# A change to a kernel

A Trainium2 kernel in raw Bass. Each change is traced through the code before it is run; then its result is given, and at the end why.

## The inputs

From the reference program:

~~~python
D_MODEL = 1024
BATCH = 1
SEQ = 512
DEPTH = 2
N_MIXERS = 2
N_POOL_LAYERS = (DEPTH + 1) // 2
N_ATTN_LAYERS = DEPTH // 2
POOL_WINDOWS = (2, 4, 8, 16)
N_POOL_GROUPS = len(POOL_WINDOWS)
POOL_GC = D_MODEL // N_POOL_GROUPS
HEAD_DIM = 64
N_HEADS = D_MODEL // HEAD_DIM
N_KV_HEADS = 4
N_GROUPS = N_HEADS // N_KV_HEADS
WINDOW = 128
BLOCK = 128
QKV_DIM = (N_HEADS + 2 * N_KV_HEADS) * HEAD_DIM
D_FF = 2816
CONV_W = 3
RMS_EPS = 1e-6
DEPTH_2 = 1
N_MIXERS_2 = 4
D_FF_2 = 4 * D_MODEL
CONV_KERNEL = 31
SHORT_CONV = 3
FOX_HEADS = 16
FOX_HEAD_DIM = D_MODEL // FOX_HEADS
Q_BLOCK = 128
GLA_HEADS = 4
GLA_DK = D_MODEL // 2
GLA_DV = D_MODEL
GLA_DK_HEAD = GLA_DK // GLA_HEADS
GLA_DV_HEAD = GLA_DV // GLA_HEADS
GLA_GATE_RANK = 16
GLA_TAU = 16.0
GLA_CHUNK = 64
_drawn_inputs = setup_inputs
def setup_inputs(seed=0):
    out = dict(first_inputs(seed))
    for name, value in second_inputs(seed + 1).items():
        if name != "x":
            out[name + "_2"] = value
    return out
def setup_inputs(seed=0):
    import zlib
    import numpy as np
    out = dict(_drawn_inputs(seed))
    spreads = {}
    factors = {'attn_b_qkv': 3.691,
     'attn_sinks': 3.156,
     'ffn_conv_b': 3.04,
     'a_b_in_2': 4.511,
     'a_ln_b_2': 5.132,
     'a_b_out_2': 3.093}
    for name, (base, spread) in spreads.items():
        noise = np.random.default_rng([zlib.crc32(name.encode()), seed]).standard_normal(out[name].shape)
        drawn = base * np.exp(spread * noise) if base else spread * noise
        out[name] = jnp.asarray(drawn.astype(out[name].dtype))
    for name, factor in factors.items():
        out[name] = (out[name] * factor).astype(out[name].dtype)
    return out
~~~

## The kernel

This version passes the check below. Parts that the changes do not touch are left out, as marked.

~~~python
from contextlib import ExitStack
import numpy as np
import concourse.bass as bass
from concourse import mybir
F32 = mybir.dt.float32
F32R = mybir.dt.float32r
ALU = mybir.AluOpType
ACT = mybir.ActivationFunctionType
AX_X = mybir.AxisListType.X
P = 128
D = 1024
T = 512
C = D // P
NBLK = T // P
EPS = 1e-6
WINDOWS = (2, 4, 8, 16)
PAD = max(WINDOWS)
HEADS, KV, HD = 16, 4, 64
REP = HEADS // KV
FF_PAIRS = 2816 // P
FF_PARTS = (8, 8, 6)
MLP_PARTS = (8, 8, 8, 8)
TAPS = 31
PE_TAPS = (8, 7, 6, 6, 6, 6, 11, 12)
DIAGS = 3
POOL_TAPS = (11, 11, 11, 11, 11, 11, 10, 5)
LATE_TAPS = (4, 5, 6, 6, 6, 6, 1, 0)
PARTS = 6
SLOTS = 4
AHEAD = 3
KT = 8
MASKED = -1.0e30
OVERLAY = 17584
MIX_STEPS = 16
VEC_PARTS = [("pool_b", C), ("pool_scale", C), ("g_mix0", C), ("g_mix1", C), ("g_ffn0", C), ("g_ffn1", C),
             ("g_final", C), ("g_mix2", C), ("g_mlp2", C), ("b_qkv", 12), ("b_in", 2 * C), ("conv_b", C),
             ("ln_g", C), ("ln_b", C), ("b_out", C), ("sinks", HEADS), ("glu", 2 * FF_PAIRS * 8),
             ("conv_w", C * TAPS)]
VEC = {}
_at = 0
for _name, _n in VEC_PARTS:
    VEC[_name] = _at
    _at += _n
VEC_COLS = _at
CST_DIST, CST_INV, CST_ID = 0, 2 * P, 2 * P + PAD
CST_COLS = CST_ID + P
SLOPE = [float(np.float32(2.0 ** (-8.0 / HEADS * (h + 1)))) for h in range(HEADS)]
QKV_ORDER = (8, 10, 0, 1, 2, 3, 9, 11, 4, 5, 6, 7)
FIRST_UNITS = 6
STEPS = [(pr, n, ih) for pr in range(2) for n in range(NBLK) for ih in range(2)]
QKV_SLOT_TILES, WO_SLOT_TILES = 7, 8
WO_SLOT = 7
WO_HALVES = [(kh, th, c) for kh in range(2) for th in range(2) for c in range(C)]
SPLIT_SLOT = {0: (9,), 1: (10,), 2: (11,), 4: (12,), 5: (13,), 6: (14,), 7: (15,), 12: (16,), 13: (17,), 14: (18,), 15: (19,)}
QKV_EVICT_SLOT = {1: 6, 3: 8}
QKV_EVICT_EARLY = {3: 7, 5: 9, 6: 10, 7: 11}
QKV_OUT_SLOT = {2: 6, 3: 7, 4: 8, 5: 9, 6: 10, 7: 11}
V1_SLOT = 4
HALF_SLOT = 16
class Phase:
    def __init__(self, name, weights, units, tiles, unit, chain):
        self.name, self.weights, self.units, self.tiles = name, weights, units, tiles
        self.unit, self.chain = unit, chain
        self.end_chain = chain + (2 * units if name == "pool" else units)
def plan(w):
    phases, unit, chain = {}, 0, 0
    def add(name, weights, units, tiles):
        nonlocal unit, chain
        phases[name] = ph = Phase(name, weights, units, tiles, unit, chain)
        unit, chain = unit + units, ph.end_chain
    def add_mlp(kind, parts, per_part):
        order = [("up", 0)]
        for q in range(1, len(parts)):
            order += [("up", q), ("down", q - 1)]
        order.append(("down", len(parts) - 1))
        for what, q in order:
            if what == "up":
                add(f"{kind}_up{q}", w[f"{kind}_up{q}"], per_part * parts[q], C)
            else:
                add(f"{kind}_down{q}", w[f"{kind}_down{q}"], C, parts[q])
# ... lines 81 to 89 left out
def row(t, c):
    if isinstance(c, int):
        return t[:, c, :]
    return t[:, bass.ds(c, 1), :].rearrange("p o n -> p (o n)")
def col(t, e):
    return t[:, e:e + 1] if isinstance(e, int) else t[:, bass.ds(e, 1)]
def run(eng, step, n, peel_first=False, peel_last=False):
    lo, hi = int(peel_first), n - int(peel_last)
    if peel_first:
        step(0)
    if hi - lo == 1:
        step(lo)
    elif hi > lo:
        with eng.Fori(lo, hi) as i:
            step(i)
    if peel_last:
        step(n - 1)
def build(nc, xT, vec_in, cst_in, w_in, out):
    ph, UNITS, CHAINS = plan(w_in)
    order = list(ph.values())
    with ExitStack() as ctx:
        def sb(name, shape, dt=F32, scope=ctx):
            return scope.enter_context(nc.sbuf_tensor(name, shape, dt))
        def sem(name):
            return ctx.enter_context(nc.semaphore(name))
# ... lines 115 to 130 left out
        with ExitStack() as own:
            ohi = sb("ohi", [P, C, T], F32R, own)
        with ExitStack() as own:
            qkvT = sb("qkvT", [P, 12, T], F32, own)
            olo = sb("olo", [P, C, T], F32R, own)
            vt = sb("vt", [P, NBLK, 2, P], F32, own)
            prob = sb("prob", [P, 3, REP, 2 * P], F32, own)
            pT = sb("pT", [P, 2, 2, REP * P], F32, own)
            stat = sb("stat", [P, 6, NBLK * KV, REP], F32, own)
        with ExitStack() as own:
            ylo = sb("ylo", [P, C, T], F32R, own)
            yhi = sb("yhi", [P, C, T], F32R, own)
        with ExitStack() as own:
            hv = sb("hv", [P, C, T], F32, own)
            hc = sb("hc", [P, 2, TAPS - 1 + T], F32, own)
            dg = sb("dg", [P, DIAGS, max(PE_TAPS) * P], F32, own)
            tapped = sb("tapped", [P, PARTS, T], F32, own)
        sb("overlay", [P, OVERLAY])
        res = sb("res", [P, C, T])
        raw = sb("raw", [P, SLOTS, KT * P])
        vec = sb("vec", [P, VEC_COLS])
        cst = sb("cst", [P, CST_COLS])
        ones = sb("ones", [P, P])
        eps = sb("eps", [P, 5])
        gfm = sb("gfm", [P, C])
        pbs = sb("pbs", [P, C])
        q_scale = sb("q_scale", [P, C])
        r1 = sb("r1", [P, T])
        rms = sb("rms", [P, T])
        rinv = sb("rinv", [P, T])
# ... lines 161 to 163 left out
        tmp = sb("tmp", [P, 4, T])
        gate = sb("gate", [P, 2, T])
        prod = sb("prod", [P, 2, T])
        bank = [ctx.enter_context(nc.psum_tensor(f"bank{b}", [P, T], F32)) for b in range(8)]
        acc = bank[0:4]
# ... lines 169 to 177 left out
        chain_done = sem("chain_done")
        acc_free = sem("acc_free")
# ... lines 180 to 214 left out
        pT_done = sem("pT_done")
        pT_ready = sem("pT_ready")
        pv_done = sem("pv_done")
        p_scaled = sem("p_scaled")
        o_hi = sem("o_hi")
        o_lo = sem("o_lo")
        x2_ready = sem("x2_ready")
        sig_ready = sem("sig_ready")
        hc_ready = sem("hc_ready")
        diag_ready = sem("diag_ready")
        conv_done = sem("conv_done")
        tapped_ready = sem("tapped_ready")
        tapped_steps = sem("tapped_steps")
        tap_steps = sem("tap_steps")
        late_steps = sem("late_steps")
        hv_ready = sem("hv_ready")
        mean_done = sem("mean_done")
        xc_ready = sem("xc_ready")
        xcsq_ready = sem("xcsq_ready")
# ... lines 234 to 241 left out
        ident = cst[:, CST_ID:CST_ID + P]
        def v(name, e=0):
            return col(vec, VEC[name] + e)
        qb, qs = pbs, q_scale
        dist = cst[:, CST_DIST:CST_DIST + 2 * P]
        def o_at(t, s):
            pr, n, ih = STEPS[s]
            return t[:, 4 * pr:4 * pr + 4, n * P:(n + 1) * P].rearrange("p (h i) q -> p h i q", h=2)[:, :, ih, :]
        def wo_unit_end(j):
            return WO_HALVES[j][1] == 1 and WO_HALVES[j][2] % 2 == 1
        def wo_ends(j):
            return sum(wo_unit_end(i) for i in range(j + 1))
        def wait_wo_evicted(eng, j):
            if wo_unit_end(j):
                eng.wait_ge(acc_free, ph["wo"].chain + wo_ends(j))
            else:
                eng.wait_ge(wo_free, j + 1 - wo_ends(j))
        def square_of(c):
            return sq[:, c] if c < 2 else tmp[:, c - 2] if c < 6 else gate[:, c - 6]
        on = slice(PAD, PAD + P + PAD)
        NORMS = ["pool", "ffn0", "qkv", "ffn1", "ain", "mlp"]
        GAIN = {"pool": "g_mix0", "ffn0": "g_ffn0", "qkv": "g_mix1", "ffn1": "g_ffn1", "mlp": "g_mlp2"}
        X = {"ffn0": 0, "qkv": C, "ffn1": 2 * C, "ain": 4 * C, "mlp": 5 * C}
        SS = {"ffn0": 1, "qkv": 10, "ffn1": 19, "ain": 36, "mlp": 36 + 17}
        SQ = {"ffn0": 0, "qkv": 8, "ffn1": 16, "ain": 32, "mlp": 48}
        ND = {"ffn0": 0, "qkv": 1, "ffn1": 2, "ain": 3, "mlp": 5}
        RR = {"pool": 0, "ffn0": 1, "qkv": 2, "ffn1": 3, "ain": 4, "mlp": 7}
        pair0, act0 = {}, {}
        pairs = acts = 0
# ... lines 271 to 278 left out
        def used(unit):
            return 2 * unit + 2 if isinstance(unit, int) and unit < 4 else unit + 5
        def loads(base, i, k):
            return 16 * (i + (base + k) // SLOTS + 1)
        block = ctx.enter_context(nc.Block())
        @block.sync
        def _(sp):
            def load(p, i, k):
                unit = p.unit + SLOTS * i + k
                if isinstance(unit, int) and unit < SLOTS:
                    free, at = None, unit - p.unit
                elif isinstance(i, int):
                    free, at = unit - SLOTS + 1, SLOTS * i + k
                else:
                    free, at = sp.snap(unit - SLOTS + 1), sp.snap(SLOTS * i + k)
                if free is None and k:
                    sp.wait_ge(x_in[k], 16)
                src = p.weights[at] if isinstance(at, int) else \
                    p.weights[bass.ds(at, 1)].rearrange("o p n -> p (o n)")
                if free is not None:
                    sp.wait_ge(lo_done, free)
                sp.dma_start(raw[:, k, 0:p.tiles * P], src).then_inc(w_loaded[k], 16)
            def load_qkv(p, e):
                sp.wait_ge(lo_done, p.unit + e - SLOTS + 1)
                sp.dma_start(raw[:, e % SLOTS, :], p.weights[QKV_ORDER[e]]).then_inc(w_loaded[e % SLOTS], 16)
            def load_wo(p, e):
                kh, c = e // SLOTS, 2 * (e % SLOTS)
                sp.wait_ge(lo_done, p.unit + e - SLOTS + 1)
                sp.dma_start(raw[:, e % SLOTS, :].rearrange("p (c n) -> p c n", c=2),
                             p.weights[c:c + 2, :, 4 * kh * P:4 * (kh + 1) * P].rearrange("c p n -> p c n"))\
                    .then_inc(w_loaded[e % SLOTS], 16)
            for p in order:
                if p.name in ("qkv", "wo"):
                    for e in range(p.units):
                        (load_qkv if p.name == "qkv" else load_wo)(p, e)
                else:
                    run(sp, lambda i: [load(p, i, k) for k in range(SLOTS)], p.units // SLOTS)
            last = ph["mlp_down3"]
            for c in range(C):
                sp.wait_ge(acc_free, last.chain + c + 1)
                sp.dma_start(out[:, c, :], res[:, c, :]).then_inc(stored, 16)
            sp.wait_ge(stored, 16 * C)
        @block.gpsimd
        def _(pool):
            pool.wait_ge(setup, 1)
            pool.wait_ge(cst_loaded, 16)
            nc.gpsimd.tensor_copy(near[:, 0, PAD:PAD + P], ident).then_inc(near_steps, 1)
            for g in range(4):
                pool.wait_ge(near_steps, g + 2)
# ... lines 328 to 330 left out
            def add_squares(name):
                per = 2 if name == "ain" else 1
                for n in range(per * C):
                    which, buf = (n % 2, n % 2) if name == "ain" else (0, n % 2)
                    pool.wait_ge(sq_ready, SQ[name] + n + 1)
                    pool.wait_ge(ssum_ready, SS[name] + n + 1)
                    nc.gpsimd.tensor_tensor(ssum[:, which, :], ssum[:, which, :], sq[:, buf, :], ALU.add)\
                        .then_inc(ssum_ready, 1)
            add_squares("ffn0")
            add_squares("qkv")
            for s in range(len(STEPS)):
# ... lines 342 to 344 left out
                nc.gpsimd.tensor_tensor(a, a, stat[:, 5, s, :].rearrange("p (i o) -> p i o", o=1)
                                        .broadcast_to([P, REP, 2 * P - k0]), ALU.mult).then_inc(p_scaled, 1)
            for m in range(2 * C):
                at = slice(m // C * 2 * P, (m // C + 1) * 2 * P)
# ... lines 349 to 370 left out
        def _(pe):
            def three(out_, hi, lo, mh, ml, first, last):
                nc.tensor.matmul(out_, hi, mh, start=first, stop=False)
                nc.tensor.matmul(out_, hi, ml, start=False, stop=False)
                return nc.tensor.matmul(out_, lo, mh, start=False, stop=last)
            def chain(p, i, k, hi, lo):
                chain_no = p.chain + SLOTS * i + k
                pe.wait_ge(lo_done, p.unit + SLOTS * i + k + 1)
                pe.wait_ge(acc_free, chain_no - 3)
                for t in range(p.tiles):
                    w = slice(t * P, (t + 1) * P)
                    mm = three(acc[k][:], whi[:, k, w], wlo[:, k, w], hi[:, t, :], lo[:, t, :],
                               t == 0, t == p.tiles - 1)
                mm.then_inc(chain_done, 1)
            def first_chains(name, norm_name, n=2):
                p = ph[name]
# ... lines 387 to 400 left out
            def sum_features(name, which=0):
                adds = 17 if name in ("ain", "ffn1") else 9
                pe.wait_ge(ssum_ready, SS[name] + adds)
                if which == 0:
                    pe.wait_ge(rms_ready, RR[name])
                nc.tensor.matmul(norm[which][:], ones[:], ssum[:, which, :], start=True, stop=True)\
                    .then_inc(norm_done, 1)
            def project(name, first, peel_last=False):
                p = ph[name]
                def step(i):
                    peeled = first is not None and isinstance(i, int) and i == 0
                    n = 2 if peeled else 0
                    if peeled:
                        first_chains(name, first, n)
                    for k in range(n, SLOTS):
                        chain(p, i, k, xh, xl)
                run(pe, step, p.units // SLOTS - int(peel_last), peel_first=first is not None)
            def down(name, buf, acts_before):
                p = ph[name]
                pe.wait_ge(act_lo, acts_before + p.tiles)
                run(pe, lambda i: [chain(p, i, k, ahi[:, buf], alo[:, buf]) for k in range(SLOTS)],
                    C // SLOTS)
            def feed_forward(kind, parts):
                for q in range(len(parts)):
                    project(f"{kind}_up{q}", kind if q == 0 else None)
                    if q:
                        down(f"{kind}_down{q - 1}", (q - 1) % 2, act0[f"{kind}_up{q - 1}"])
                q = len(parts) - 1
                down(f"{kind}_down{q}", q % 2, act0[f"{kind}_up{q}"])
# ... lines 430 to 443 left out
            def token_sums(g):
                pe.wait_ge(pair_summed, g + 1)
                for b in range(NBLK):
                    mm = nc.tensor.matmul(norm[0][:, 0:NBLK], square_of(2 * g)[:, b * P:(b + 1) * P], pick[:, b, :],
                                          start=(g == 0 and b == 0), stop=(g == 3 and b == NBLK - 1))
                if g == 3:
                    mm.then_inc(sqsum_done, 1)
# ... lines 451 to 480 left out
            def keys(n):
                return P if n == 0 else 0
# ... lines 483 to 496 left out
            def transposes(s):
                n = STEPS[s][1]
                pe.wait_ge(p_scaled, s + 1)
                if s >= 1:
                    pe.wait_ge(pT_ready, s)
                for b in range(keys(n) // P, 2):
                    for j in range(REP):
                        mm = nc.tensor.transpose(bank[4 + b][:, j * P:(j + 1) * P],
                                                 prob[:, s % 3, j, b * P:(b + 1) * P], ident)
                mm.then_inc(pT_done, 1)
# ... lines 507 to 521 left out
            def value_transposes(pr):
                pe.wait_ge(qkv_ready, 8 if pr else 2)
                if pr:
                    pe.wait_ge(v_ready, 1)
                for n in range(NBLK):
                    mm = nc.tensor.transpose(bank[7][:, n * P:(n + 1) * P],
                                             qkvT[:, 10 + pr, n * P:(n + 1) * P], ident)
                mm.then_inc(vT_done, 1)
            def qkv_tile(x):
                u, t = FIRST_UNITS + x // C, x % C
                k, w = u % SLOTS, slice(t * P, (t + 1) * P)
                if t == 0:
                    pe.wait_ge(lo_done, p.unit + u + 1)
                    pe.wait_ge(acc_free, p.chain + u - 1)
                mm = three(acc[u % 2][:], whi[:, k, w], wlo[:, k, w], xh[:, t, :], xl[:, t, :], t == 0, t == C - 1)
                if t == C - 1:
                    mm.then_inc(chain_done, 1)
            def wo_tile(x):
                j, t = x // 4, x % 4
# ... lines 541 to 546 left out
                if t == 0:
                    pe.wait_ge(lo_done, unit + 1)
                    pe.wait_ge(o_lo, 8 * kh + 4 * th + 4)
                    if j < 2:
                        pe.wait_ge(acc_free, wo.chain - 1 + j)
                    elif last_pass and c in (2, 3):
                        pe.wait_ge(biased, REP * len(STEPS))
                    else:
                        wait_wo_evicted(pe, j - 4 if last_pass and c >= 4 else j - 2)
                mm = three(at[:, 0:2 * P], whi[:, k, w], wlo[:, k, w], ohi[:, 4 * kh + t, tok_],
                           olo[:, 4 * kh + t, tok_], t == 0, t == 3)
                if t == 3:
                    mm.then_inc(chain_done if wo_unit_end(j) else wo_done, 1)
            qkv_left, wo_left = iter(range(8 * (12 - FIRST_UNITS))), iter(range(4 * len(WO_HALVES)))
            def dense(s):
                if s < WO_SLOT:
                    for _, x in zip(range(QKV_SLOT_TILES), qkv_left):
                        qkv_tile(x)
                else:
                    for _ in range(WO_SLOT_TILES):
                        wo_tile(next(wo_left))
# ... lines 568 to 586 left out
                if s:
                    dense(s)
            for x in wo_left:
                wo_tile(x)
            wait_wo_evicted(pe, len(WO_HALVES) - 3)
            feed_forward("ffn1", FF_PARTS)
            p = ph["ain"]
            def convolve(c):
                b = c % 2
                pe.wait_ge(hc_ready, c + 2)
                pe.wait_ge(diag_ready, c + 1)
                if c >= 2:
                    pe.wait_ge(hv_ready, c - 1)
                for k in range(PE_TAPS[c]):
                    w = slice(k * P, (k + 1) * P)
                    mm = nc.tensor.matmul(bank[6 + b][:], dg[:, c % DIAGS, w], hc[:, b, k:k + T],
                                          start=(k == 0), stop=(k == PE_TAPS[c] - 1))
                mm.then_inc(conv_done, 1)
            def feature_sum(c):
                if c == 0:
                    pe.wait_ge(rms_ready, RR["ain"] + 2)
                pe.wait_ge(hv_ready, c + 1)
                mm = nc.tensor.matmul(norm[0][:], ones[:], hv[:, c, :], start=(c == 0), stop=(c == C - 1))
                if c == C - 1:
                    mm.then_inc(mean_done, 1)
            for c in range(C):
# ... lines 613 to 628 left out
            pe.wait_ge(lo_done, p.unit + 2)
            pe.wait_ge(acc_free, p.chain - 2)
            for t in range(C):
                pe.wait_ge(ln_lo, t + 1)
                w = slice(t * P, (t + 1) * P)
                for k in range(2):
                    mm = three(acc[k][:], whi[:, k, w], wlo[:, k, w], yhi[:, t, :], ylo[:, t, :],
                               t == 0, t == C - 1)
                    if t == C - 1:
                        mm.then_inc(chain_done, 1)
            for k in range(2, p.units):
                chain(p, k // SLOTS, k % SLOTS, yhi, ylo)
            feed_forward("mlp", MLP_PARTS)
        @block.scalar
        def _(act):
            def split_hi(base, i, k, tiles=KT):
                if isinstance(i, int) and base + SLOTS * i + k >= UNITS:
                    return
                s, unit = k % SLOTS, base + SLOTS * i + k
                act.wait_ge(w_loaded[s], loads(base, i, k))
                if not (isinstance(unit, int) and unit < SLOTS):
                    act.wait_ge(chain_done, used(unit - SLOTS))
                nc.scalar.activation(whi[:, s, 0:tiles * P], raw[:, s, 0:tiles * P], ACT.Copy)\
                    .then_inc(hi_done, 1)
            def prepare(name, c, buf, reads_done):
# ... lines 654 to 657 left out
                if name in SS:
                    act.wait_ge(ssum_ready, SS[name] + (1 + 2 * c if name == "ain" else c))
                if reads_done:
                    act.wait_ge(chain_done, reads_done)
                nc.scalar.activation(row(xh, c), row(res, c), ACT.Copy, scale=gain).then_inc(xh_ready, 1)
                if name == "ain":
                    nc.scalar.activation(sq[:, 0, :], row(res, c), ACT.Square).then_inc(sq_ready, 1)
# ... lines 665 to 668 left out
            def root(name, which=0):
                act.wait_ge(norm_done, ND[name] + 1)
                nc.scalar.activation(rms[:], norm[which][:], ACT.Sqrt, scale=1.0 / D, bias=eps[:, 0:1])\
                    .then_inc(rms_ready, 1)
            def finish(name, norm_name, reads_done):
                p = ph[name]
                def step(i):
                    for k in range(SLOTS):
                        split_hi(p.unit, i, k + AHEAD)
                        act.wait_ge(acc_free, p.chain + SLOTS * i + k + 1)
                        prepare(norm_name, SLOTS * i + k, k % 2, reads_done)
                run(act, step, C // SLOTS)
            def plain(name, peel_last=False):
                p = ph[name]
                run(act, lambda i: [split_hi(p.unit, i, k + AHEAD) for k in range(SLOTS)], p.units // SLOTS,
                    peel_last=peel_last)
# ... lines 685 to 709 left out
            def mlp_up(name, buf, first, buffer_free):
                p, act_base = ph[name], act0[name]
                def step(i):
                    for k in range(SLOTS):
                        split_hi(p.unit, i, k + AHEAD)
                        if first and isinstance(i, int) and i == 0 and k == 0:
                            root(first)
                        act.wait_ge(prod_ready, act_base + SLOTS * i + k + 1)
                        act.wait_ge(chain_done, buffer_free)
                        nc.scalar.activation(row(ahi[:, buf], SLOTS * i + k), tmp[:, k, :], ACT.Copy)\
                            .then_inc(act_hi, 1)
                run(act, step, p.units // SLOTS, peel_first=bool(first))
# ... lines 722 to 747 left out
            def square(c):
                if c % 2 == 0:
                    act.wait_ge(x_in[c // 2], 16)
                nc.scalar.activation(square_of(c), res[:, c, :], ACT.Square).then_inc(squared, 1)
            def weigh_pooled(g):
                act.wait_ge(w_loaded[g], 16)
                nc.scalar.activation(wg[:, g, 0, :].rearrange("p (o n) -> p o n", o=2),
                                     raw[:, g, 0:4 * P].rearrange("p (o t n) -> p o t n", o=2, t=2)[:, :, 0, :],
                                     ACT.Copy, scale=v("g_mix0", 2 * g)).then_inc(hi_done, 1)
            def bias_residual(c):
                act.wait_ge(chain_done, 2 * (c // 2) + 2)
                nc.scalar.activation(res[:, c, :], res[:, c, :], ACT.Identity, bias=col(pbs, c))\
                    .then_inc(res_biased, 1)
            def weigh_mixed(b):
                nc.scalar.activation(mixed[:, b], mix[:, 1 if b == 0 else 0], ACT.Copy, scale=rinv4[:, b:b + 1])\
                    .then_inc(mixed_act, 1)
# ... lines 764 to 789 left out
            def qkv_out(u):
                m = QKV_ORDER[u]
                act.wait_ge(acc_free, p.chain + u + 1)
                if m < C:
                    act.wait_ge(q_scales, 2)
                    nc.scalar.activation(row(qkvT, m), tmp[:, u % SLOTS, :], ACT.Identity, bias=qb[:, m:m + 1],
                                         scale=qs[:, m:m + 1]).then_inc(qkv_ready, 1)
                else:
                    nc.scalar.activation(row(qkvT, m), tmp[:, u % SLOTS, :], ACT.Identity, bias=v("b_qkv", m))\
                        .then_inc(qkv_ready, 1)
            def copy_v(pr):
                act.wait_ge(vT_done, pr + 1)
                nc.scalar.activation(vt[:, :, pr, :], bank[7][:].rearrange("p (n d) -> p n d", n=NBLK),
                                     ACT.Copy).then_inc(v_ready, 1)
            def exps(s):
                k0 = P if STEPS[s][1] == 0 else 0
                act.wait_ge(max_steps, 2 * (s + 1))
                for i in range(REP):
                    a = prob[:, s % 3, i, k0:2 * P]
                    nc.scalar.activation(a, a, ACT.Exp, bias=stat[:, 1, s, i:i + 1],
                                         accum_out=stat[:, 3, s, i:i + 1])
                nc.scalar.activation(stat[:, 4, s, :], stat[:, 2, s, :], ACT.Exp).then_inc(exp_done, 1)
            def copy_pT(s):
                b0 = 1 if STEPS[s][1] == 0 else 0
                act.wait_ge(pT_done, s + 1)
                if s >= 2:
                    act.wait_ge(pv_done, s - 1)
                for b in range(b0, 2):
                    last = nc.scalar.activation(pT[:, s % 2, b, :], bank[4 + b][:], ACT.Copy)
                last.then_inc(pT_ready, 1)
            def out_hi(s):
                act.wait_ge(pv_done, s + 1)
                nc.scalar.activation(o_at(ohi, s), bank[6][:, 0:2 * P].rearrange("p (j q) -> p j q", j=2), ACT.Copy)\
                    .then_inc(o_hi, 1)
            def prepare_half(m):
                th, c = divmod(m, C)
                at = slice(th * 2 * P, (th + 1) * 2 * P)
                wait_wo_evicted(act, len(WO_HALVES) - 2 * C + m)
                act.wait_ge(ssum_ready, SS["ffn1"] + m)
                act.wait_ge(chain_done, ph["qkv"].end_chain)
                nc.scalar.activation(xh[:, c, at], res[:, c, at], ACT.Copy, scale=v("g_ffn1", c)).then_inc(xh_ready, 1)
                nc.scalar.activation(sq[:, m % 2, at], res[:, c, at], ACT.Square).then_inc(sq_ready, 1)
            last = len(STEPS) - 1
            act.wait_ge(vec_loaded, 16)
# ... lines 834 to 857 left out
            for m in range(2 * (last + 4 - HALF_SLOT), 2 * C):
                if m in (C + 1, C + 3, C + 5):
                    split_hi(wo.unit, 0, C + (m - C) // 2)
                prepare_half(m)
            feed_forward("ffn1", FF_PARTS, 1, "ain")
            p = ph["ain"]
            def diagonals(c):
                if c >= DIAGS:
                    act.wait_ge(conv_done, c - DIAGS + 1)
                for k in range(PE_TAPS[c]):
                    last = nc.scalar.activation(dg[:, c % DIAGS, k * P:(k + 1) * P], ident, ACT.Copy,
                                                scale=v("conv_w", c * TAPS + k))
                last.then_inc(diag_ready, 1)
            def products(c, ks):
                for k in ks:
                    n = sum(POOL_TAPS[:c]) + k
                    if n >= PARTS:
                        m = n - PARTS
                        cm = next(j for j in range(C) if m < sum(POOL_TAPS[:j + 1]))
                        act.wait_ge(tapped_steps, sum(POOL_TAPS[:cm]) - cm + max(m - sum(POOL_TAPS[:cm]), 1))
                    tap = PE_TAPS[c] + k
                    nc.scalar.activation(tapped[:, n % PARTS, :], hc[:, c % 2, tap:tap + T], ACT.Identity,
                                         scale=v("conv_w", c * TAPS + tap),
                                         bias=v("conv_b", c) if k == 0 else 0.0).then_inc(tapped_ready, 1)
            nc.scalar.activation(eps[:, 3:4], eps[:, 0:1], ACT.Sqrt)
            for c in range(C):
                if c < C - 1:
                    split_hi(p.unit, 0, 2 * c + AHEAD)
                if c == 0:
                    act.wait_ge(rinv_ready, 6)
                    nc.scalar.activation(rms[:], rinv[:], ACT.Sqrt, scale=1.0 / D, bias=eps[:, 1:2])\
                        .then_inc(rms_ready, 1)
                    nc.scalar.activation(r1[:], norm[0][:], ACT.Sqrt, scale=1.0 / D, bias=eps[:, 0:1])\
                        .then_inc(rms_ready, 1)
                    diagonals(0)
                act.wait_ge(acc_free, p.chain + 2 * c + 2)
                nc.scalar.activation(gate[:, c % 2, :], tmp[:, 2 * (c % 2) + 1, :], ACT.Sigmoid,
                                     bias=v("b_in", C + c)).then_inc(sig_ready, 1)
                if c < C - 1:
                    split_hi(p.unit, 0, 2 * c + 1 + AHEAD)
                if 1 <= c < C - 1:
                    products(c - 1, range(PARTS, POOL_TAPS[c - 1]))
                act.wait_ge(hc_ready, c + 2)
                if c == C - 1:
                    products(c - 1, range(PARTS, POOL_TAPS[c - 1]))
                products(c, range(min(PARTS, POOL_TAPS[c])))
# ... lines 904 to 913 left out
            act.wait_ge(sqsum_done, 2)
            nc.scalar.activation(rms[:], norm[1][:], ACT.Sqrt, scale=1.0 / D, bias=eps[:, 0:1]).then_inc(rms_ready, 1)
            for c in range(C):
                act.wait_ge(ln_scaled, c + 1)
                nc.scalar.activation(hv[:, c, :], hv[:, c, :], ACT.Silu, scale=v("ln_g", c), bias=v("ln_b", c))\
                    .then_inc(ln_silu, 1)
                act.wait_ge(ln_silu, c + 1)
                nc.scalar.activation(yhi[:, c, :], hv[:, c, :], ACT.Copy).then_inc(ln_hi, 1)
            finish("aout", "mlp", ph["ain"].end_chain)
            feed_forward("mlp", MLP_PARTS, None, None)
        @block.vector
        def _(dve):
            V = nc.vector
            def split_lo(base, i, k, tiles=KT):
                if isinstance(i, int) and base + SLOTS * i + k >= UNITS:
                    return
                s = k % SLOTS
                dve.wait_ge(hi_done, base + SLOTS * i + k + 1)
                V.tensor_tensor(wlo[:, s, 0:tiles * P], raw[:, s, 0:tiles * P],
                                whi[:, s, 0:tiles * P].bitcast(F32), ALU.subtract).then_inc(lo_done, 1)
            def prepare(name, c):
                gain = col(gfm, c) if name == "ain" else v(GAIN[name], c)
                dve.wait_ge(xh_ready, X[name] + c + 1)
                V.scalar_tensor_tensor(row(xl, c), row(res, c), gain, row(xh, c).bitcast(F32),
                                       op0=ALU.mult, op1=ALU.subtract).then_inc(xl_ready, 1)
            def invert(name, k0):
                dve.wait_ge(rms_ready, RR[name] + 1)
                V.reciprocal(rinv[:], rms[:]).then_inc(rinv_ready, 1)
                if name in SS:
                    V.memset(ssum[:], 0.0).then_inc(ssum_ready, 1)
                dve.wait_ge(rinv_ready, k0)
            def add_residual(p, i, k):
                c = SLOTS * i + k
                dve.wait_ge(chain_done, p.chain + c + 1)
                V.tensor_tensor(row(res, c), acc[k][:], row(res, c), ALU.add).then_inc(acc_free, 1)
            def finish(name, norm_name, out_bias=None):
                p = ph[name]
                def step(i):
                    for k in range(SLOTS):
                        c = SLOTS * i + k
                        if out_bias:
                            V.scalar_tensor_tensor(row(res, c), row(res, c), v("g_final", c), r1[:],
                                                   op0=ALU.mult, op1=ALU.mult).then_inc(x2_ready, 1)
                            dve.wait_ge(x2_ready, c + 1)
                            dve.wait_ge(chain_done, p.chain + c + 1)
                            V.scalar_tensor_tensor(row(res, c), acc[k][:], v(out_bias, c), row(res, c),
                                                   op0=ALU.add, op1=ALU.add).then_inc(acc_free, 1)
                        else:
                            add_residual(p, i, k)
# ... lines 963 to 965 left out
            def plain_down(name, peel_last=False):
                p = ph[name]
                def step(i):
                    for k in range(SLOTS):
                        split_lo(p.unit, i, k + AHEAD)
                        add_residual(p, i, k)
                run(dve, step, C // SLOTS, peel_last=peel_last)
# ... lines 973 to 1055 left out
            def weigh_pooled(g):
                dve.wait_ge(hi_done, g + 1)
                V.tensor_scalar(wg[:, g, 1, :].rearrange("p (o n) -> p o n", o=2),
                                raw[:, g, 0:4 * P].rearrange("p (o t n) -> p o t n", o=2, t=2)[:, :, 1, :],
                                v("g_mix0", 2 * g + 1), None, ALU.mult).then_inc(lo_done, 1)
            def pair_squares(g):
                dve.wait_ge(squared, 2 * g + 2)
                V.tensor_tensor(square_of(2 * g), square_of(2 * g), square_of(2 * g + 1), ALU.add)\
                    .then_inc(pair_summed, 1)
            def evict_pooled(n):
                g, h = divmod(n, 2)
                dve.wait_ge(chain_done, n + 1)
                V.tensor_copy(zT[:, g, 2 * h:2 * h + 2, :], acc[n % 4][:].rearrange("p (b d) -> p b d", b=2))\
                    .then_inc(acc_free, 1)
# ... lines 1070 to 1084 left out
            def weigh_mixed(b):
                V.tensor_scalar(mixed[:, b], mix[:, 0], rinv4[:, b:b + 1], None, ALU.mult).then_inc(mixed_dve, 1)
            def add_pooled(c):
                dve.wait_ge(mean_ready, c + 1)
                dve.wait_ge(res_biased, c + 1)
                V.scalar_tensor_tensor(res[:, c, :], bank[4 + c % 4][:], v("pool_scale", c), res[:, c, :],
                                       op0=ALU.mult, op1=ALU.add).then_inc(pooled, 1)
# ... lines 1092 to 1124 left out
            def qkv_evict(u):
                dve.wait_ge(chain_done, p.chain + u + 1)
                if u >= SLOTS:
                    dve.wait_ge(qkv_ready, u - SLOTS + 1)
                V.tensor_tensor(tmp[:, u % SLOTS, :], acc[u % SLOTS if u < FIRST_UNITS else u % 2][:], rinv[:],
                                ALU.mult).then_inc(acc_free, 1)
# ... lines 1131 to 1150 left out
            def denominators(s):
                dve.wait_ge(exp_done, s + 1)
                V.tensor_tensor(stat[:, 4, s, :], stat[:, 3, s, :], stat[:, 4, s, :], ALU.add).then_inc(den_steps, 1)
                dve.wait_ge(den_steps, 2 * s + 1)
                V.reciprocal(stat[:, 5, s, :], stat[:, 4, s, :]).then_inc(den_steps, 1)
            def out_lo(s):
                dve.wait_ge(o_hi, s + 1)
                V.tensor_tensor(o_at(olo, s), bank[6][:, 0:2 * P].rearrange("p (j q) -> p j q", j=2),
                                o_at(ohi, s).bitcast(F32), ALU.subtract).then_inc(o_lo, 1)
            def prepare_half(m):
                th, c = divmod(m, C)
                at = slice(th * 2 * P, (th + 1) * 2 * P)
                dve.wait_ge(xh_ready, X["ffn1"] + m + 1)
                V.scalar_tensor_tensor(xl[:, c, at], res[:, c, at], v("g_ffn1", c), xh[:, c, at].bitcast(F32),
                                       op0=ALU.mult, op1=ALU.subtract).then_inc(xl_ready, 1)
            def wo_add(j):
                kh, th, c = WO_HALVES[j]
                if wo_unit_end(j):
                    dve.wait_ge(chain_done, wo.chain + wo_ends(j))
                else:
                    dve.wait_ge(wo_done, j + 1 - wo_ends(j))
                at = acc[j % 2 + 2 * (kh == 1 and th == 1 and c % 4 >= 2)]
                half = res[:, c, th * 2 * P:(th + 1) * 2 * P]
                V.tensor_tensor(half, at[:, 0:2 * P], half, ALU.add)\
                    .then_inc(acc_free if wo_unit_end(j) else wo_free, 1)
            last = len(STEPS) - 1
            dve.wait_ge(vec_loaded, 16)
# ... lines 1178 to 1214 left out
            p = ph["ain"]
            V.memset(hc[:, :, 0:TAPS - 1], 0.0).then_inc(hc_ready, 1)
            LATE_START = 2
            def own_taps(c):
                return range(PE_TAPS[c] + POOL_TAPS[c], TAPS - LATE_TAPS[c])
            def late_taps(c):
                return range(TAPS - LATE_TAPS[c], TAPS)
            def own_tap(c, n, k):
                x, w = hc[:, c % 2, k:k + T], v("conv_w", c * TAPS + k)
                if n == 0:
                    V.tensor_scalar(taps[:], x, w, None, ALU.mult).then_inc(tap_steps, 1)
                    return
                dve.wait_ge(tap_steps, sum(len(own_taps(j)) for j in range(c)) + n)
                V.scalar_tensor_tensor(hv[:, c, :] if n == len(own_taps(c)) - 1 else taps[:], x, w, taps[:],
                                       op0=ALU.mult, op1=ALU.add).then_inc(tap_steps, 1)
            def late_tap(c, n, k):
                x, w, at = hc[:, c % 2, k:k + T], v("conv_w", c * TAPS + k), bank[6 + c % 2][:]
                if n == 0:
                    dve.wait_ge(conv_done, c + 1)
                else:
                    dve.wait_ge(late_steps, sum(LATE_TAPS[:c]) + c + n)
                V.scalar_tensor_tensor(at, x, w, at, op0=ALU.mult, op1=ALU.add).then_inc(late_steps, 1)
            def collect(c):
                dve.wait_ge(tapped_steps, sum(POOL_TAPS[:c + 1]) - c - 1)
                dve.wait_ge(tap_steps, sum(len(own_taps(j)) for j in range(c + 1)))
                V.tensor_tensor(hv[:, c, :], prod[:, c % 2, :], hv[:, c, :], ALU.add).then_inc(late_steps, 1)
                dve.wait_ge(late_steps, sum(LATE_TAPS[:c + 1]) + c + 1)
                dve.wait_ge(conv_done, c + 1)
                V.tensor_tensor(hv[:, c, :], bank[6 + c % 2][:], hv[:, c, :], ALU.add).then_inc(hv_ready, 1)
            for c in range(C):
                b = c % 2
                if c == 0:
                    split_lo(p.unit, 0, AHEAD)
                    dve.wait_ge(norm_done, ND["ain"] + 2)
                    V.tensor_scalar(rinv[:], norm[0][:], EPS, None, ALU.mult).then_inc(rinv_ready, 1)
                    dve.wait_ge(rinv_ready, 5)
                    V.tensor_tensor(rinv[:], norm[1][:], rinv[:], ALU.add).then_inc(rinv_ready, 1)
                    V.memset(ssum[:], 0.0).then_inc(ssum_ready, 1)
                    dve.wait_ge(rms_ready, RR["ain"] + 1)
                    V.reciprocal(rinv[:], rms[:]).then_inc(rinv_ready, 1)
                    dve.wait_ge(rinv_ready, 7)
                for j in range(2):
                    k = 2 * b + j
                    dve.wait_ge(chain_done, p.chain + 2 * c + j + 1)
                    V.tensor_tensor(tmp[:, k, :], acc[k][:], rinv[:], ALU.mult).then_inc(acc_free, 1)
                if 0 < c < C - 1:
                    split_lo(p.unit, 0, 2 * c + AHEAD)
                dve.wait_ge(sig_ready, c + 1)
                if c >= 2:
                    dve.wait_ge(tapped_ready, sum(POOL_TAPS[:c - 1]))
                    dve.wait_ge(conv_done, c - 1)
                V.scalar_tensor_tensor(hc[:, b, TAPS - 1:TAPS - 1 + T], tmp[:, 2 * b, :], v("b_in", c),
                                       gate[:, b, :], op0=ALU.add, op1=ALU.mult).then_inc(hc_ready, 1)
                dve.wait_ge(hc_ready, c + 2)
                own, late = own_taps(c), late_taps(c - 1) if c else []
                for n in range(max(len(own), len(late) + LATE_START)):
                    if n < len(own):
                        own_tap(c, n, own[n])
                    if n == 2 and c < C - 1:
                        split_lo(p.unit, 0, 2 * c + 1 + AHEAD)
                    if 0 <= n - LATE_START < len(late):
                        late_tap(c - 1, n - LATE_START, late[n - LATE_START])
                if c:
                    collect(c - 1)
            collect(C - 1)
            split_lo(p.unit, 0, 2 * C - 2 + AHEAD)
            dve.wait_ge(mean_done, 1)
            for c in range(C):
                V.scalar_tensor_tensor(hv[:, c, :], norm[0][:], -1.0 / D, hv[:, c, :],
                                       op0=ALU.mult, op1=ALU.add).then_inc(xc_ready, 1)
            for n, (c, e) in enumerate(((4, 5), (6, 7), (4, 6))):
                dve.wait_ge(xcsq_ready, 6 if n == 0 else C)
# ... lines 1287 to 1290 left out
            dve.wait_ge(rms_ready, RR["mlp"])
            V.reciprocal(rinv[:], rms[:]).then_inc(rinv_ready, 1)
            dve.wait_ge(rinv_ready, 8)
            for c in range(C):
                V.tensor_tensor(hv[:, c, :], hv[:, c, :], rinv[:], ALU.mult).then_inc(ln_scaled, 1)
                if c >= 2:
                    dve.wait_ge(ln_hi, c - 1)
# ... lines 1298 to 1307 left out
def _units(w):
    k, n = w.shape
    return np.ascontiguousarray(w.reshape(k // P, P, n // P, P).transpose(2, 1, 0, 3).reshape(n // P, P, k))
def _cols(v_):
    return v_.reshape(-1, P).T
def kernel(**inputs):
# ... lines 1314 to 1321 left out
        at = 0
# ... lines 1323 to 1328 left out
    def by_head(t):
        return t.reshape(t.shape[:-1] + (HEADS, HD))[..., heads, :].reshape(t.shape)
# ... lines 1331 to 1336 left out
    at = 0
# ... lines 1338 to 1361 left out
    aps = {k: nc.dram_tensor(k, t.shape, F32, kind="ExternalInput").ap() for k, t in arrays.items()}
    out = nc.dram_tensor("outT", (P, C, T), F32, kind="ExternalOutput").ap()
# ... lines 1364 to 1368 left out
~~~

## The check

Each version is built for the chip and then run in the instruction-level simulator with its race detector on. The run must end, and the outputs must be finite and agree with the reference within bounds. A version can fail by a data race, a semaphore race, a deadlock, NaN or inf, wrong values, a read of memory that it has not written, or a refusal by the build. The simulator fills memory that was never written with NaN and refuses most reads of bytes that still belong to an earlier tile.

## Change 1, to the kernel above

~~~diff
--- before.py
+++ after.py
@@ -21,10 +21,13 @@
 FF_PARTS = (8, 8, 6)
 MLP_PARTS = (8, 8, 8, 8)
 TAPS = 31
-PE_TAPS = (8, 7, 6, 6, 6, 6, 11, 12)
+PE_TAPS = (10, 8, 8, 8, 8, 8, 14, 12)
+SHIFTS = 2
+GROUP = P // SHIFTS
+GATE_AT = 6
 DIAGS = 3
 POOL_TAPS = (11, 11, 11, 11, 11, 11, 10, 5)
-LATE_TAPS = (4, 5, 6, 6, 6, 6, 1, 0)
+LATE_TAPS = (4, 5, 6, 6, 6, 6, 0, 0)
 PARTS = 6
 SLOTS = 4
 AHEAD = 3
@@ -137,14 +140,17 @@
             prob = sb("prob", [P, 3, REP, 2 * P], F32, own)
             pT = sb("pT", [P, 2, 2, REP * P], F32, own)
             stat = sb("stat", [P, 6, NBLK * KV, REP], F32, own)
+            pair_w = sb("pair_w", [P, SHIFTS, C * TAPS], F32, own)
+            pair_id = sb("pair_id", [P, GROUP], F32, own)
         with ExitStack() as own:
             ylo = sb("ylo", [P, C, T], F32R, own)
             yhi = sb("yhi", [P, C, T], F32R, own)
         with ExitStack() as own:
             hv = sb("hv", [P, C, T], F32, own)
             hc = sb("hc", [P, 2, TAPS - 1 + T], F32, own)
-            dg = sb("dg", [P, DIAGS, max(PE_TAPS) * P], F32, own)
+            dg = sb("dg", [P, DIAGS, max(PE_TAPS) // SHIFTS, SHIFTS, GROUP], F32, own)
             tapped = sb("tapped", [P, PARTS, T], F32, own)
+            shifted = sb("shifted", [P, 2, SHIFTS, max(PE_TAPS) - SHIFTS + T], F32, own)
         sb("overlay", [P, OVERLAY])
         res = sb("res", [P, C, T])
         raw = sb("raw", [P, SLOTS, KT * P])
@@ -221,6 +227,8 @@
         x2_ready = sem("x2_ready")
         sig_ready = sem("sig_ready")
         hc_ready = sem("hc_ready")
+        hc_shifted = sem("hc_shifted")
+        pairs_loaded = sem("pairs_loaded")
         diag_ready = sem("diag_ready")
         conv_done = sem("conv_done")
         tapped_ready = sem("tapped_ready")
@@ -293,6 +301,8 @@
                     free, at = sp.snap(unit - SLOTS + 1), sp.snap(SLOTS * i + k)
                 if free is None and k:
                     sp.wait_ge(x_in[k], 16)
+                if p.name == "ain":
+                    at = at ^ 1
                 src = p.weights[at] if isinstance(at, int) else \
                     p.weights[bass.ds(at, 1)].rearrange("o p n -> p (o n)")
                 if free is not None:
@@ -307,11 +317,41 @@
                 sp.dma_start(raw[:, e % SLOTS, :].rearrange("p (c n) -> p c n", c=2),
                              p.weights[c:c + 2, :, 4 * kh * P:4 * (kh + 1) * P].rearrange("c p n -> p c n"))\
                     .then_inc(w_loaded[e % SLOTS], 16)
+            def load_pairs():
+                w, i = VEC["conv_w"], CST_ID
+                for s in range(SHIFTS):
+                    rows = slice(s * GROUP, (s + 1) * GROUP)
+                    sp.dma_start(pair_id[rows, :], cst_in[0:GROUP, i:i + GROUP]).then_inc(pairs_loaded, 16)
+                    for g in range(SHIFTS):
+                        n = C * TAPS - s
+                        sp.dma_start(pair_w[rows, g, 0:n], vec_in[g * GROUP:(g + 1) * GROUP, w + s:w + s + n])\
+                            .then_inc(pairs_loaded, 16)
+            def shift_hc(c):
+                n = PE_TAPS[c] - SHIFTS + T
+                sp.wait_ge(hc_ready, c + 2)
+                if c >= 2:
+                    sp.wait_ge(conv_done, c - 1)
+                for g in range(SHIFTS):
+                    for s in range(SHIFTS):
+                        sp.dma_start(shifted[s * GROUP:(s + 1) * GROUP, c % 2, g, 0:n],
+                                     hc[g * GROUP:(g + 1) * GROUP, c % 2, s:s + n]).then_inc(hc_shifted, 16)
+            def load_conv_stage():
+                ain, aout = ph["ain"], ph["aout"]
+                shifts = {min(2 * c + KT - 1, 2 * C + SLOTS): c for c in range(C)}
+                for n in range(ain.units + aout.units):
+                    p, e = (ain, n) if n < ain.units else (aout, n - ain.units)
+                    load(p, e // SLOTS, e % SLOTS)
+                    if n in shifts:
+                        shift_hc(shifts[n])
             for p in order:
                 if p.name in ("qkv", "wo"):
+                    if p.name == "qkv":
+                        load_pairs()
                     for e in range(p.units):
                         (load_qkv if p.name == "qkv" else load_wo)(p, e)
-                else:
+                elif p.name == "ain":
+                    load_conv_stage()
+                elif p.name != "aout":
                     run(sp, lambda i: [load(p, i, k) for k in range(SLOTS)], p.units // SLOTS)
             last = ph["mlp_down3"]
             for c in range(C):
@@ -593,14 +633,16 @@
             p = ph["ain"]
             def convolve(c):
                 b = c % 2
-                pe.wait_ge(hc_ready, c + 2)
+                pe.wait_ge(hc_shifted, 16 * SHIFTS * SHIFTS * (c + 1))
                 pe.wait_ge(diag_ready, c + 1)
                 if c >= 2:
                     pe.wait_ge(hv_ready, c - 1)
-                for k in range(PE_TAPS[c]):
-                    w = slice(k * P, (k + 1) * P)
-                    mm = nc.tensor.matmul(bank[6 + b][:], dg[:, c % DIAGS, w], hc[:, b, k:k + T],
-                                          start=(k == 0), stop=(k == PE_TAPS[c] - 1))
+                pairs = PE_TAPS[c] // SHIFTS
+                for q in range(pairs):
+                    for g in range(SHIFTS):
+                        mm = nc.tensor.matmul(bank[6 + b][g * GROUP:(g + 1) * GROUP, :], dg[:, c % DIAGS, q, g, :],
+                                              shifted[:, b, g, SHIFTS * q:SHIFTS * q + T],
+                                              start=(q == 0), stop=(q == pairs - 1))
                 mm.then_inc(conv_done, 1)
             def feature_sum(c):
                 if c == 0:
@@ -864,9 +906,13 @@
             def diagonals(c):
                 if c >= DIAGS:
                     act.wait_ge(conv_done, c - DIAGS + 1)
-                for k in range(PE_TAPS[c]):
-                    last = nc.scalar.activation(dg[:, c % DIAGS, k * P:(k + 1) * P], ident, ACT.Copy,
-                                                scale=v("conv_w", c * TAPS + k))
+                if c == 0:
+                    act.wait_ge(pairs_loaded, 16 * SHIFTS * (SHIFTS + 1))
+                for q in range(PE_TAPS[c] // SHIFTS):
+                    e = c * TAPS + SHIFTS * q
+                    for g in range(SHIFTS):
+                        last = nc.scalar.activation(dg[:, c % DIAGS, q, g, :], pair_id[:], ACT.Copy,
+                                                    scale=pair_w[:, g, e:e + 1])
                 last.then_inc(diag_ready, 1)
             def products(c, ks):
                 for k in ks:
@@ -890,8 +936,8 @@
                     nc.scalar.activation(r1[:], norm[0][:], ACT.Sqrt, scale=1.0 / D, bias=eps[:, 0:1])\
                         .then_inc(rms_ready, 1)
                     diagonals(0)
-                act.wait_ge(acc_free, p.chain + 2 * c + 2)
-                nc.scalar.activation(gate[:, c % 2, :], tmp[:, 2 * (c % 2) + 1, :], ACT.Sigmoid,
+                act.wait_ge(acc_free, p.chain + 2 * c + 1)
+                nc.scalar.activation(gate[:, c % 2, :], tmp[:, 2 * (c % 2), :], ACT.Sigmoid,
                                      bias=v("b_in", C + c)).then_inc(sig_ready, 1)
                 if c < C - 1:
                     split_hi(p.unit, 0, 2 * c + 1 + AHEAD)
@@ -1241,6 +1287,10 @@
                 dve.wait_ge(late_steps, sum(LATE_TAPS[:c + 1]) + c + 1)
                 dve.wait_ge(conv_done, c + 1)
                 V.tensor_tensor(hv[:, c, :], bank[6 + c % 2][:], hv[:, c, :], ALU.add).then_inc(hv_ready, 1)
+            def evict(c, j):
+                k = 2 * (c % 2) + j
+                dve.wait_ge(chain_done, p.chain + 2 * c + j + 1)
+                V.tensor_tensor(tmp[:, k, :], acc[k][:], rinv[:], ALU.mult).then_inc(acc_free, 1)
             for c in range(C):
                 b = c % 2
                 if c == 0:
@@ -1253,17 +1303,15 @@
                     dve.wait_ge(rms_ready, RR["ain"] + 1)
                     V.reciprocal(rinv[:], rms[:]).then_inc(rinv_ready, 1)
                     dve.wait_ge(rinv_ready, 7)
-                for j in range(2):
-                    k = 2 * b + j
-                    dve.wait_ge(chain_done, p.chain + 2 * c + j + 1)
-                    V.tensor_tensor(tmp[:, k, :], acc[k][:], rinv[:], ALU.mult).then_inc(acc_free, 1)
+                    evict(0, 0)
+                evict(c, 1)
                 if 0 < c < C - 1:
                     split_lo(p.unit, 0, 2 * c + AHEAD)
                 dve.wait_ge(sig_ready, c + 1)
                 if c >= 2:
                     dve.wait_ge(tapped_ready, sum(POOL_TAPS[:c - 1]))
                     dve.wait_ge(conv_done, c - 1)
-                V.scalar_tensor_tensor(hc[:, b, TAPS - 1:TAPS - 1 + T], tmp[:, 2 * b, :], v("b_in", c),
+                V.scalar_tensor_tensor(hc[:, b, TAPS - 1:TAPS - 1 + T], tmp[:, 2 * b + 1, :], v("b_in", c),
                                        gate[:, b, :], op0=ALU.add, op1=ALU.mult).then_inc(hc_ready, 1)
                 dve.wait_ge(hc_ready, c + 2)
                 own, late = own_taps(c), late_taps(c - 1) if c else []
@@ -1272,6 +1320,8 @@
                         own_tap(c, n, own[n])
                     if n == 2 and c < C - 1:
                         split_lo(p.unit, 0, 2 * c + 1 + AHEAD)
+                    if n == GATE_AT and c < C - 1:
+                        evict(c + 1, 0)
                     if 0 <= n - LATE_START < len(late):
                         late_tap(c - 1, n - LATE_START, late[n - LATE_START])
                 if c:
~~~

### Trace

1. Hunks in order.
- Constants: `PE_TAPS` becomes (10, 8, 8, 8, 8, 8, 14, 12), `LATE_TAPS[6]` becomes 0, and `SHIFTS`=2, `GROUP`=64, `GATE_AT`=6 are new.
- SBUF: `pair_w` and `pair_id` join the attention scope. `dg` is reshaped and `shifted` is added in the conv scope.
- Semaphores: `hc_shifted`, `pairs_loaded`.
- sync: ain weights are loaded at `at ^ 1`. `load_pairs`, `shift_hc` and `load_conv_stage` are added.
- PE: `convolve` issues two 64-column matmuls per tap pair into halves of bank 6+b.
- scalar: `diagonals` is built from the pairs. The gate waits for `2 * c + 1` and reads `tmp[:, 2b]`.
- vector: `evict(c, j)` is added. (0,0) and (c,1) stay in front, and (c+1,0) moves to `n == GATE_AT`. The value half is read from `tmp[:, 2b+1]`.

2. Scope sizes, in words. Attention: 6144+4096+1024+3072+2048+384 = 16768, plus 496 and 64 = 17328, below 17584. Conv: hv 4096, hc 1084, dg 3*7*2*64 = 2688, tapped 3072, shifted 2*2*524 = 2096, in all 13036. Does conv overwrite `pair_w` at 16768? No, its sizes add up to 13036. `ylo` and `yhi` end at 8192. The scopes in lines 115 to 130 are left out, so overlap with ffn1's buffers is not decided here.

3. Pair contents. Row s*64+j of `pair_w[:, g, e]` is `vec_in[g*64+j, w+s+e]`, which is tap e+s of channel g*64+j. `shifted` row s*64+j holds hc of channel g*64+j moved by s, and is read from 2q. The sum over both halves gives taps 2q and 2q+1. Column 247 of `pair_w` for s=1 is unwritten, but the largest e is 7*31+10 = 227, so it is never read. There are six pair DMAs, or 96, and `16 * SHIFTS * (SHIFTS + 1)` is 96, the whole total.

4. Matmul form. The contraction is over 128 rows, M=64, and the outputs start at partition 0 or 64. The Trainium skill's PSUM page says `first_mm` clears the bank only in the quadrants written, so the two open groups, in quadrants 0-1 and 2-3, do not clear each other. Widths: 2q+512 is at most 12+512 = 524 for 14 taps, which fits `shifted`.

5. Buffer reuse. Does DVE overwrite hc while the shift DMA reads it? For c=2 DVE waits `conv_done, c - 1` = 1, and conv 0 itself waited for 64 on `hc_shifted`. `shift_hc` waits for the same `conv_done` before rewriting `shifted`. What remains is whether those 64 can only come from shift 0. Shift 1 is issued after `hc_ready` 3, and its four DMAs raise the same semaphore. The Trainium skill's DMA page warns that DMAs in flight sharing a semaphore can fill each other's count. Whether conv 0 precedes chain 3 on PE lies in lines 613 to 628, which are left out. This stays a possible fault.

6. sync order. `shifts` is {7:0, 9:1, 11:2, 13:3, 15:4, 17:5, 19:6, 20:7}. Load n waits for split n-4. For shift 0, n=7 needs index 3, split at the start of c=0. For shift 6, n=19 needs index 15, split at the start of c=6. For shift 7, n=20 needs index 16, split at n==2 of c=6. No cycle arises here.

7. Swapped halves. `at ^ 1` makes even chains the gate and odd chains the value. The scalar gate reads slot 2b with bias `C + c`, and DVE reads slot 2b+1 with `v("b_in", c)`. The pairing is consistent.

8. Does every `evict(c+1, 0)` run? It stands inside `for n in range(max(len(own), len(late) + LATE_START))`.
- c=0: own is range(10+11, 31-4) = range(21, 27), length 6. `late` is [], so the bound is max(6, 2) = 6 and n runs 0..5. `n == GATE_AT` needs 6 and is never true. `evict(1, 0)` is skipped.
- c=1: own is range(19, 26), length 7; late is 4+2 = 6; n reaches 6 and (2,0) runs.
- c=2: own is range(19, 25), length 6; late is 5+2 = 7; n reaches 6.
- c=3..5: late is 6+2 = 8, reached.
- c=6: own is range(24, 31), length 7; late is 8, reached, so (7,0) runs.
Only chain 2's eviction is missing.

9. Does the missing increment stop anything at once? At c=1 `evict(1, 1)` waits for chain_done +4, then raises `acc_free` to +3. The gate waits for +3, is released, and reads `tmp[:, 2]`, which holds older data. DVE then proceeds. For later c the gate's 2c+1 is reached only by (c,1), which precedes the `sig_ready` wait. PE's wait `chain_no - 3` is only made stricter, so no early bank overwrite follows. The stage ends with `acc_free` at ain's end_chain - 1.

10. Following the deficit into aout. DVE's first `acc_free` increment brings the count to `p.chain + 0`, while the scalar `finish` waits for `p.chain + SLOTS * i + k + 1` = p.chain+1 before `prepare`. If DVE's hidden lines 963 to 965 wait for `xh_ready` of the same tile, both stop there. Independently of them, the last tile's scalar wait needs p.chain+8. Only eight aout increments exist, giving p.chain+7, and DVE cannot pass the mlp preparation without `xh_ready`. The sync queue's final `sp.wait_ge(acc_free, last.chain + c + 1)` at c=7 needs the full chain total, while one increment fewer is ever made.

11. `late_steps` with `LATE_TAPS[6]` = 0: `collect(6)` waits for sum 33 + 7 = 40, made of 33 late taps plus the collects of 0..6, the seventh being its own first step. It closes. `tap_steps` counts come from the same `own_taps`, so they agree.

12. Weighing. The shared `hc_shifted` count is possible, and depends on unseen PE order. The stale gate for c=1 is certain but finite, and the run does not reach the comparison. The lost `acc_free` increment is certain on every schedule and leaves the scalar and sync waits unmet. The forecast is a hang, with the semaphore race as the main alternative.

Verdict before the run: it deadlocks (chance of passing: 3 in 100).

### Result

The version failed with a data race.

~~~text
RaceCondition: Single-core race (core 0)
READ(tmp) without proper synchronization with prior op WRITE(tmp) which is DVE instruction #939, but this READ is only synchronized with DVE instructions through #938.
Prior Instruction I-11190 : DVE TensorTensor wait:S[chain_done]>=166 out=[dt.float32@tmp_set+512:[[2048, 128], [1, 512]]] in=[dt.float32@bank1_set:[[512, 128], [1, 512]], dt.float32@rinv_set:[[512, 128], [1, 512]]] op=AluOpType.mult  update:S[acc_free]++1
Current Instruction I-11192 : DVE TensorScalarPtr wait:S[sig_ready]>=1 out=[dt.float32@hc_set+30:[[1084, 128], [1, 512]]] in=[dt.float32@tmp_set+512:[[2048, 128], [1, 512]], dt.float32@vec_set+84:[[748, 128], [1, 1]], dt.float32@gate_set:[[1024, 128], [1, 512]]] op0=AluOpType.add reverse0=False op1=AluOpType.mult reverse1=False apply_transpose=False is_tensor_scalar_addr=False is_scalar_tensor_tensor=True is_tensor_tensor_scan=False negate_second_output=False  update:S[hc_ready]++1
~~~

## Trying a fix

At c=0, `evict(0, 1)` writes `tmp[:, 1]` (offset 512) as DVE #939; the `hc` instruction reads it after `sig_ready` 1. The change lets the gate start at `acc_free` `p.chain + 2 * c + 1`, which covers only `evict(0, 0)`, hence #938. The old `2 * c + 2` covered both evictions. The change moved the value half to slot 2b+1 and set this off. The repair is a DVE wait for `2 * c + 2` before the read; restoring the gate's later wait would undo its early start. That count needs every eviction, so step 8's skipped `evict(1, 0)` must run: with `GATE_AT` at 6, the c=0 bound of 6 has to reach 7. Step 5's shared `hc_shifted` count has the same slip, a wait that does not cover its writer; `shift_hc` should wait for the earlier shifts' total.

~~~diff
--- before.py
+++ after.py
@@ -329,4 +329,6 @@
             def shift_hc(c):
                 n = PE_TAPS[c] - SHIFTS + T
+                if c:
+                    sp.wait_ge(hc_shifted, 16 * SHIFTS * SHIFTS * c)
                 sp.wait_ge(hc_ready, c + 2)
                 if c >= 2:
@@ -1312,9 +1314,10 @@
                     dve.wait_ge(tapped_ready, sum(POOL_TAPS[:c - 1]))
                     dve.wait_ge(conv_done, c - 1)
+                dve.wait_ge(acc_free, p.chain + 2 * c + 2)
                 V.scalar_tensor_tensor(hc[:, b, TAPS - 1:TAPS - 1 + T], tmp[:, 2 * b + 1, :], v("b_in", c),
                                        gate[:, b, :], op0=ALU.add, op1=ALU.mult).then_inc(hc_ready, 1)
                 dve.wait_ge(hc_ready, c + 2)
                 own, late = own_taps(c), late_taps(c - 1) if c else []
-                for n in range(max(len(own), len(late) + LATE_START)):
+                for n in range(max(len(own), len(late) + LATE_START, GATE_AT + 1)):
                     if n < len(own):
                         own_tap(c, n, own[n])
~~~

After `evict(c, 1)` exactly 2c+2 of ain's evictions have been issued, so the new DVE wait can be met and covers the write. With the bound of at least 7, all sixteen evictions run and aout's counts agree. The sync wait counts only earlier shifts, 64 each, which need nothing later. The main risk is the left-out PE order: a `feature_sum` ahead of chain 2c+2 could block the early eviction. Another hidden race is possible. Chance of passing: 72 in 100.

The patched version passed the check.

The run confirms that the three edits together pass; the patched version was not run on a chip. The DVE wait cures the reported race and keeps the gate's early start. The larger bound supplies the missing eviction. No run tested either of the other edits alone, and the need for the `hc_shifted` wait rests on left-out PE order, so "has the same slip" claims more than the printed lines show. That wait gives up overlap between successive shifts and can hold back later weight loads. Restoring the gate's old wait was the other place.

## Why change 1 failed

The deciding rule is that queue order on VectorE does not make a read after a write safe. The Trainium skill's VectorE page says so: with no semaphore and no intervening op, measured reads returned stale data, the tail of the writer's tile among them. Before the change the gate's wait for both evictions carried that order back to DVE through `sig_ready`. Whether a chip would take stale data here is not shown: the measured stale copy read only the tail of a tile, while this read takes the whole of `tmp[:, 1]` from its first column, and no version was run on a chip.

The trace in hindsight. Step 7 is true of the slots and biases but stopped short. It closed the swap with "The pairing is consistent" and never asked whether `sig_ready` still covered the value half. Step 1 had recorded the gate's wait for `2 * c + 1`. Beside `evict(c, 1)` and the read of `tmp[:, 2 * b + 1, :]`, it shows that at c=0 nothing orders the pair. Step 9 traced the same wait for the counts and for the gate's own read, and wrote "DVE then proceeds" without asking about DVE's read of the value half.

Step 8 is right by recount: at c=0 n runs 0 to 5, so `evict(1, 0)` is skipped. The hang of step 10 was not run. Step 12 ranked it first although the race lies earlier, at c=0. The shared `hc_shifted` count of step 5 was a possible semaphore race, and it was not shown by a run either. The patched version runs the skipped eviction; it keeps the shared count, but each shift after the first is issued only once the earlier shifts' increments have all arrived.

To carry over. When a change weakens another engine's wait, list every later read that was ordered only through that wait, including a VectorE read of what VectorE itself has just written. Matching slots and increment totals does not show that order.
